# Rework of the kernel's start: load order, layer-norm and projection interleaving, meta-token timing, and a split-precision first key projection

A Trainium2 kernel in Tile, reviewed for correctness before it was run.

## The reference

~~~python
import math
import jax, jax.numpy as jnp
from jax import lax
import numpy as np
D_MODEL = 1024
BATCH = 1
SEQ = 512
DEPTH = 1
N_META = 16
BLOCK_Q = 128
DIFF_HEADS = 8
DIFF_HEAD_DIM = 64
DIFF_V_DIM = 2 * DIFF_HEAD_DIM
DIFF_QK = DIFF_HEADS * 2 * DIFF_HEAD_DIM
DIFF_WIDTH = DIFF_HEADS * DIFF_V_DIM
SB_HEADS = 16
SB_HEAD_DIM = 64
SB_WIDTH = SB_HEADS * SB_HEAD_DIM
IN_SIZES = [DIFF_QK, DIFF_QK, DIFF_WIDTH, DIFF_WIDTH,
            SB_WIDTH, SB_WIDTH, SB_WIDTH, SB_WIDTH,
            D_MODEL, D_MODEL]
IN_OFFSETS = [int(v) for v in np.cumsum(IN_SIZES)[:-1]]
N_IN = int(sum(IN_SIZES))
DN_ALPHA = (2.0 * DEPTH) ** 0.25
DN_BETA = (8.0 * DEPTH) ** -0.25
LN_EPS = 1e-5
RMS_EPS = 1e-5
kernel_name = 'hybrid_diffattn_stickbreaking_gated_merge'
def layer_norm(x, g, b):
    xf = x.astype(jnp.float32)
    mu = jnp.mean(xf, axis=-1, keepdims=True)
    var = jnp.mean(jnp.square(xf - mu), axis=-1, keepdims=True)
    return ((xf - mu) * lax.rsqrt(var + LN_EPS) * g.astype(jnp.float32) + b.astype(jnp.float32)).astype(x.dtype)
def rms_norm(x, g):
    xf = x.astype(jnp.float32)
    y = xf * lax.rsqrt(jnp.mean(jnp.square(xf), axis=-1, keepdims=True) + RMS_EPS)
    return (y * g.astype(jnp.float32)).astype(x.dtype)
def block_bounds(total_len):
    bounds = [(0, N_META)]
    for t0 in range(N_META, total_len, BLOCK_Q):
        bounds.append((t0, min(t0 + BLOCK_Q, total_len)))
    return bounds
def diff_attn_block(q, k, v, q_pos, slopes, lam):
    k_pos = jnp.arange(k.shape[3])
    dist = (q_pos[:, None] - k_pos[None, :])
    s = jnp.einsum('bhcqd,bhckd->bhcqk', q, k).astype(jnp.float32) * (DIFF_HEAD_DIM ** -0.5)
    alibi = -slopes[:, None, None] * dist.astype(jnp.float32)[None]
    s = jnp.where(dist >= 0, s + alibi[None, :, None], -jnp.inf)
    p = jax.nn.softmax(s, axis=-1)
    a = p[:, :, 0] - lam * p[:, :, 1]
    return jnp.einsum('bhqk,bhkd->bhqd', a.astype(v.dtype), v)
def stick_breaking_block(q, k, v, q_pos):
    k_pos = jnp.arange(k.shape[2])
    before = k_pos[None, :] < q_pos[:, None]
    z = jnp.einsum('bhqd,bhkd->bhqk', q, k).astype(jnp.float32) * (SB_HEAD_DIM ** -0.5)
    log_keep = jnp.where(before, jax.nn.log_sigmoid(-z), 0.0)
    suffix = lax.cumsum(log_keep, axis=3, reverse=True) - log_keep
    a = jnp.where(before, jnp.exp(jax.nn.log_sigmoid(z) + suffix), 0.0)
    return jnp.einsum('bhqk,bhkd->bhqd', a.astype(v.dtype), v)
def setup_inputs(seed: int = 0) -> dict:
    key = jax.random.key(seed)
    ks = jax.random.split(key, 14)
    f32 = jnp.float32
    x = jax.random.normal(ks[0], (BATCH, SEQ, D_MODEL), f32)
    meta_tokens = jax.random.normal(ks[1], (N_META, D_MODEL), f32)
    emb_ln_g = 1.0 + 0.02 * jax.random.normal(ks[2], (D_MODEL,), f32)
    emb_ln_b = 0.02 * jax.random.normal(ks[3], (D_MODEL,), f32)
    col_scale = np.concatenate([np.full((n,), DN_BETA if i in (2, 6) else 1.0, np.float32)
                                for i, n in enumerate(IN_SIZES)])
    w_in = jax.random.normal(ks[4], (DEPTH, D_MODEL, N_IN), f32) * (D_MODEL ** -0.5) * jnp.asarray(col_scale)
    b_gate = 0.01 * jax.random.normal(ks[5], (DEPTH, 2, D_MODEL), f32)
    diff_lambda = 0.1 * jax.random.normal(ks[6], (DEPTH, 4, DIFF_HEAD_DIM), f32)
    diff_subln_g = 1.0 + 0.02 * jax.random.normal(ks[7], (DEPTH, DIFF_V_DIM), f32)
    w_br_diff = jax.random.normal(ks[8], (DEPTH, DIFF_WIDTH, D_MODEL), f32) * (DIFF_WIDTH ** -0.5) * DN_BETA
    w_br_sb = jax.random.normal(ks[9], (DEPTH, SB_WIDTH, D_MODEL), f32) * (SB_WIDTH ** -0.5) * DN_BETA
    w_out = jax.random.normal(ks[10], (DEPTH, D_MODEL, D_MODEL), f32) * (D_MODEL ** -0.5) * DN_BETA
    ln_g = 1.0 + 0.02 * jax.random.normal(ks[11], (DEPTH, D_MODEL), f32)
    ln_b = 0.02 * jax.random.normal(ks[12], (DEPTH, D_MODEL), f32)
    return {'x': x, 'meta_tokens': meta_tokens, 'emb_ln_g': emb_ln_g, 'emb_ln_b': emb_ln_b,
            'w_in': w_in, 'b_gate': b_gate, 'diff_lambda': diff_lambda, 'diff_subln_g': diff_subln_g,
            'w_br_diff': w_br_diff, 'w_br_sb': w_br_sb, 'w_out': w_out, 'ln_g': ln_g, 'ln_b': ln_b}
def reference(x, meta_tokens, emb_ln_g, emb_ln_b, w_in, b_gate, diff_lambda, diff_subln_g,
              w_br_diff, w_br_sb, w_out, ln_g, ln_b):
    B = x.shape[0]
    meta = jnp.broadcast_to(meta_tokens.astype(x.dtype)[None], (B, N_META, D_MODEL))
    h = jnp.concatenate([meta, x], axis=1)
    L = h.shape[1]
    h = layer_norm(h, emb_ln_g, emb_ln_b)
    bounds = block_bounds(L)
    slopes = 2.0 ** (-8.0 * jnp.arange(1, DIFF_HEADS + 1, dtype=jnp.float32) / DIFF_HEADS)
    for i in range(DEPTH):
        lam_init = 0.8 - 0.6 * math.exp(-0.3 * i)
        lp = diff_lambda[i].astype(jnp.float32)
        lam = jnp.exp(jnp.sum(lp[0] * lp[1])) - jnp.exp(jnp.sum(lp[2] * lp[3])) + lam_init
        proj = jnp.einsum('bld,dn->bln', h, w_in[i])
        q_d, k_d, v_d, g_d, q_s, k_s, v_s, g_s, m_d, m_s = jnp.split(proj, IN_OFFSETS, axis=-1)
        q_d = q_d.reshape(B, L, DIFF_HEADS, 2, DIFF_HEAD_DIM).transpose(0, 2, 3, 1, 4)
        k_d = k_d.reshape(B, L, DIFF_HEADS, 2, DIFF_HEAD_DIM).transpose(0, 2, 3, 1, 4)
        v_d = v_d.reshape(B, L, DIFF_HEADS, DIFF_V_DIM).transpose(0, 2, 1, 3)
        q_s = q_s.reshape(B, L, SB_HEADS, SB_HEAD_DIM).transpose(0, 2, 1, 3)
        k_s = k_s.reshape(B, L, SB_HEADS, SB_HEAD_DIM).transpose(0, 2, 1, 3)
        v_s = v_s.reshape(B, L, SB_HEADS, SB_HEAD_DIM).transpose(0, 2, 1, 3)
        outs_d, outs_s = [], []
        for (t0, t1) in bounds:
            q_pos = jnp.arange(t0, t1)
            outs_d.append(diff_attn_block(q_d[:, :, :, t0:t1], k_d[:, :, :, :t1], v_d[:, :, :t1],
                                          q_pos, slopes, lam))
            outs_s.append(stick_breaking_block(q_s[:, :, t0:t1], k_s[:, :, :t1], v_s[:, :, :t1], q_pos))
        y_d = jnp.concatenate(outs_d, axis=2)
        y_s = jnp.concatenate(outs_s, axis=2)
        y_d = rms_norm(y_d, diff_subln_g[i]) * (1.0 - lam_init)
        y_d = y_d.transpose(0, 2, 1, 3).reshape(B, L, DIFF_WIDTH)
        y_s = y_s.transpose(0, 2, 1, 3).reshape(B, L, SB_WIDTH)
        br_d = jnp.einsum('blw,wd->bld', y_d * jax.nn.silu(g_d), w_br_diff[i])
        br_s = jnp.einsum('blw,wd->bld', y_s * jax.nn.silu(g_s), w_br_sb[i])
        merged = jax.nn.sigmoid(m_d + b_gate[i, 0]) * br_d + jax.nn.sigmoid(m_s + b_gate[i, 1]) * br_s
        y = jnp.einsum('bld,de->ble', merged, w_out[i])
        h = layer_norm(DN_ALPHA * h + y, ln_g[i], ln_b[i])
    return h[:, N_META:].astype(x.dtype)
_drawn_inputs = setup_inputs
def setup_inputs(seed=0):
    import zlib
    import numpy as np
    out = dict(_drawn_inputs(seed))
    spreads = {}
    factors = {'meta_tokens': 4.293,
     'emb_ln_g': 2.765,
     'emb_ln_b': 2.734,
     'b_gate': 34.679,
     'diff_lambda': 5.519,
     'diff_subln_g': 34.807,
     'ln_g': 7.984,
     'ln_b': 8.168}
    for name, (base, spread) in spreads.items():
        noise = np.random.default_rng([zlib.crc32(name.encode()), seed]).standard_normal(out[name].shape)
        drawn = base * np.exp(spread * noise) if base else spread * noise
        out[name] = __import__('jax').numpy.asarray(drawn.astype(out[name].dtype))
    for name, factor in factors.items():
        out[name] = (out[name] * factor).astype(out[name].dtype)
    return out
~~~

## The kernel before

This version passed the check below.

~~~python
from contextlib import ExitStack
import concourse.bass as bass
import concourse.tile as tile
from concourse import mybir
from concourse.bass import ds, ts
from concourse.masks import make_identity
from concourse._compat import with_exitstack
F32 = mybir.dt.float32
F32R = mybir.dt.float32r
BF16 = mybir.dt.bfloat16
AF = mybir.ActivationFunctionType
ALU = mybir.AluOpType
PSUM = bass.MemoryType.PSUM
P = 128
D = 1024
KT = D // P
S = 512
M = 16
L = M + S
NB = S // P
H2 = L // 2
EPS = 1e-5
LAM_INIT = 0.8 - 0.6
DN_ALPHA = 2.0 ** 0.25
NKEY = [M + P * (i + 1) for i in range(NB)]
AOFF = [0, 256, 640, 1152]
AW = 1792
ZOFF = [0, 144, 416, 816]
ZW = 1344
COL = dict(qd=0, kd=1024, vd=2048, gd=3072, qs=4096, ks=5120, vs=6144, gs=7168, md=8192, ms=9216)
ORDERED = [mybir.EngineType.PE, mybir.EngineType.DVE, mybir.EngineType.Activation, mybir.EngineType.Pool]
WARM = 14
TD = (0.85, 11.0, 14.5)
QOFF = [0, 96, 224, 352, 480]
LO, HI = slice(0, 64), slice(64, 128)
@with_exitstack
def hybrid_block_kernel(ctx: ExitStack, tc: tile.TileContext, x, meta, emb_g, emb_b, w_in, b_gate,
                        diff_lambda, subln_g, w_br_d, w_br_s, w_out, ln_g, ln_b, out):
    nc = tc.nc
    v, s, g, pe = nc.vector, nc.scalar, nc.gpsimd, nc.tensor
    w_in = w_in[0].rearrange("(k p) n -> p k n", p=P)
    w_br_d = w_br_d[0].rearrange("(k p) n -> p k n", p=P)
    w_br_s = w_br_s[0].rearrange("(k p) n -> p k n", p=P)
    w_out = w_out[0].rearrange("(k p) n -> p k n", p=P)
    const = ctx.enter_context(tc.tile_pool(name="const", bufs=1))
    hpool = ctx.enter_context(tc.tile_pool(name="hT", bufs=1))
    wpool = ctx.enter_context(tc.tile_pool(name="w", bufs=3))
    ypool = ctx.enter_context(tc.tile_pool(name="y", bufs=1))
    gpool = ctx.enter_context(tc.tile_pool(name="g", bufs=6))
    early = ExitStack()
    apool = early.enter_context(tc.tile_pool(name="a", bufs=3))
    pj = ctx.enter_context(tc.tile_pool(name="pj", bufs=3, space=PSUM))
    psc = ctx.enter_context(tc.tile_pool(name="psc", bufs=2, space=PSUM))
    ptp = ctx.enter_context(tc.tile_pool(name="ptp", bufs=2, space=PSUM))
    pav = ctx.enter_context(tc.tile_pool(name="pav", bufs=1, space=PSUM))
    UNITS = [("d", h) for h in range(8)] + [("s", p) for p in range(8)]
    seq = [("qd", 0), ("qd", 1), ("kd", 0), ("vd", 0)]
    for u, (kind, n) in enumerate(UNITS):
        if u + 1 < len(UNITS):
            seq += [(x + UNITS[u + 1][0], UNITS[u + 1][1]) for x in "kv"]
            if u + 2 < len(UNITS):
                seq.append(("q" + UNITS[u + 2][0], UNITS[u + 2][1]))
            if kind == "s":
                seq += [("gd", n), ("gs", n)]
    seq += [("gd", 7), ("md", 0), ("ms", 0), ("md", 1), ("gs", 7)]
    MERGE = [[(1, 1), (0, 2), (1, 2)]] + [[(0, j + 2), (1, j + 2)] for j in range(1, 6)] + [[], []]
    for j in range(8):
        seq += [("m" + "ds"[c], i) for c, i in MERGE[j]]
        seq += [("bd", j), ("bs", j)]
    raws, split = [], []
    raw0 = ypool.tile([P, 4, KT, P], F32, tag="ys", name="raw0")
    AHEAD = 2
    def load(n):
        while len(raws) < min(n, len(seq)):
            kind, i = seq[len(raws)]
            src, c = {"bd": (w_br_d, i * P), "bs": (w_br_s, i * P)}.get(kind) or (w_in, COL[kind] + i * P)
            n0 = len(raws)
            raw = raw0[:, n0] if n0 < 4 else wpool.tile([P, KT, P], F32, tag="raw", name="raw", bufs=3)
            nc.sync.dma_start(raw, src[:, :, c:c + P])
            raws.append(raw)
    def hi(n, half):
        if half == 0:
            assert len(split) == n
            split.append([wpool.tile([P, KT, P], F32R, tag=w, name=w) for w in ("wh", "wl")])
        o = ts(half, 4)
        s.copy(split[n][0][:, o, :], raws[n][:, o, :])
    def lo(n, half, eng=v):
        o = ts(half, 4)
        wh, wl = split[n]
        eng.tensor_tensor(wl[:, o, :], raws[n][:, o, :], wh[:, o, :].bitcast(F32), op=ALU.subtract)
    def prep(n, half):
        load(n + 2)
        if n < len(seq):
            hi(n, half)
            lo(n, half)
    state = {"n": 0}
    def weights(kind, i):
        n = state["n"]
        assert seq[n] == (kind, i), (seq[n], kind, i)
        state["n"] += 1
        return n, *split[n]
    start = ExitStack()
    sp = start.enter_context(tc.tile_pool(name="start", bufs=1))
    rp = start.enter_context(tc.tile_pool(name="startr", bufs=2))
    rows = sp.tile([16, P], F32, name="rows")
    nc.scalar.dma_start(rows[0:8], emb_g.rearrange("(k p) -> k p", p=P))
    nc.scalar.dma_start(rows[8:16], emb_b.rearrange("(k p) -> k p", p=P))
    s.preload_act_table_set("natural_log_exp_and_others")
    xts = [sp.tile([P, D], F32, name=f"xt{i}") for i in range(NB)]
    xns = [sp.tile([P, D], F32, name=f"xn{i}") for i in range(NB)]
    mt = sp.tile([P, D], F32, name="mt")[:M]
    small = sp.tile([P, 512], F32, name="small")
    rows2, lamb = small[:17, :P], small[:, P:P + 256].rearrange("p (a d) -> p a d", a=4)
    for o in (ts(0, 512), ts(1, 512)):
        nc.sync.dma_start(xts[0][:, o], x[0, ts(0, P), o])
    nc.sync.dma_start(xts[1], x[0, ts(1, P), :])
    load(1)
    nc.sync.dma_start(xts[2], x[0, ts(2, P), :])
    load(2)
    nc.sync.dma_start(xts[3], x[0, ts(3, P), :])
    nc.sync.dma_start(mt, meta)
    nc.sync.dma_start(rows2[0:16], b_gate[0].rearrange("a (k p) -> (a k) p", p=P))
    nc.sync.dma_start(rows2[16:17], subln_g)
    load(4)
    nc.sync.dma_start(lamb, diff_lambda[0].rearrange("a d -> (a d)").partition_broadcast(P))
    load(6)
    idents = const.tile([P, 192], F32, name="idents")
    ident, turned = idents[:, 32:32 + P], idents[:, :P]
    make_identity(nc, ident)
    g.tensor_copy(idents[:, :32], ident[:, 96:])
    negone = const.tile([P, 1], F32, name="negone")
    g.memset(negone, -1.0)
    neghalf = const.tile([P, 1], F32, name="neghalf")
    g.memset(neghalf, -0.5)
    epsr = const.tile([P, 1], F32, name="epsr")
    g.memset(epsr, EPS)
    ones = sp.tile([P, P], F32, name="ones")
    g.memset(ones, 1.0 / P)
    onesm = const.tile([P, P], F32R, name="onesm")
    v.tensor_copy(onesm, ones)
    cols = const.tile([P, 33], F32, name="cols")
    g08 = const.tile([P, 1], F32, name="g08")
    nlam = const.tile([P, 1], F32, name="nlam")
    xmv = const.tile([P, NB, 2], F32, name="xmv")
    xrs = const.tile([P, NB], F32, name="xrs")
    hTh = hpool.tile([P, KT, 48 + L], F32R, tag="hTh", name="hTh")[:, :, 48:]
    hTl = hpool.tile([P, KT, 48 + L], F32R, tag="hTl", name="hTl")[:, :, 48:]
    neg = const.tile([P, M + P], F32, name="neg")
    g.memset(neg, 0.0)
    g.affine_select(neg, neg, pattern=[[-1, M + P]], compare_op=ALU.is_gt, fill=-1e30, base=M, channel_multiplier=1)
    def rstd_of(pool, var, rs, n):
        e = pool.tile([P, 1], F32, tag="lne", name="lne")
        g.tensor_tensor(e[:n], var, epsr[:n], op=ALU.add)
        g.tensor_tensor(rs, e[:n], neghalf[:n], op=ALU.pow)
    first = len(nc.cur_bb.bb.instructions)
    warm = pj.tile([P, 512], F32, tag="pj", name="warm")[:, :P]
    def fill(count):
        for n in range(count):
            pe.matmul(warm, ident, ident, start=True, stop=True)
    fill(WARM)
    av0 = pav.tile([P, 512], F32, tag="av", name="cp")
    pe.transpose(av0[:, :16], rows, ident[:16, :16])
    mmv = sp.tile([M, 2], F32, name="mmv")
    mrs = sp.tile([M, 1], F32, name="mrs")
    mn = sp.tile([M, D], F32, name="mn")
    stt, nmr = {}, {}
    def stats(i, c):
        if c == 0:
            stt[i] = rp.tile([P, 2, 6], F32, tag="lnst", name="lnst", bufs=5)
        xt, n = (xts[i], P) if i < NB else (mt, M)
        v.bn_stats(stt[i][:n, c, :], xt[:, ts(c, 512)])
    def rstd(i, shift=False):
        mv, rs, n = (xmv[:, i, :], xrs[:, i:i + 1], P) if i < NB else (mmv, mrs, M)
        v.bn_aggr(mv, stt[i][:n])
        rstd_of(rp, mv[:, 1:2], rs, n)
        if shift:
            nmr[i] = rp.tile([P, 1], F32, tag="nmr", name="nmr")
            g.tensor_tensor(nmr[i], mv[:, 0:1], negone, op=ALU.mult)
            g.tensor_tensor(nmr[i], nmr[i], rs, op=ALU.mult)
    def norm_s(i, o):
        s.activation(xns[i][:, o], xts[i][:, o], AF.Identity, scale=xrs[:, i:i + 1], bias=nmr[i])
    def norm_v(i, o):
        v.tensor_scalar(xns[i][:, o], xts[i][:, o], xmv[:, i, 0:1], xrs[:, i:i + 1], op0=ALU.subtract, op1=ALU.mult)
    def turn(i, tps, ks=range(KT)):
        for k in ks:
            pe.transpose(tps[k // 2][:, ts(2 * (k % 2) + i % 2, P)], xns[i][:, ts(k, P)], ident)
    A0 = [[apool.tile([P, S], F32R, tag=f"A{c}", name=f"A{c}") for c in range(2)] for n in range(2)]
    HEADS = ((0, LO, HI), (1, HI, LO))
    def q_hi(n):
        for c, own, _ in HEADS:
            s.activation(A0[n][c][own], pss[n][own], AF.Copy, scale=0.125)
    def q_lo(n):
        for c, own, oth in HEADS:
            a = A0[n][c]
            v.scalar_tensor_tensor(a[oth], pss[n][own], 0.125, a[own].bitcast(F32), op0=ALU.mult, op1=ALU.subtract)
    def banks(*of):
        return [pool.tile([P, 512], F32, tag=tag, name="bank") for pool, tag in of]
    PJ, SC, TP, AV = (pj, "pj"), (psc, "sc"), (ptp, "tp"), (pav, "av")
    X0, X1 = ts(0, 512), ts(1, 512)
    state["n"] = 2
    split += [None] * 3
    hF = ypool.tile([P, KT, L], F32, tag="yd", name="hF")
    tps = [banks(SC, SC, TP, TP), banks(AV)]
    pss = banks(PJ, PJ)
    tm = None
    def scaled(b, k, eng=s):
        o, i = hF[:, k, ds(M + P * b, P)], tps[b // 2][k // 2][:, ts(2 * (k % 2) + b % 2, P)]
        if eng is s:
            s.activation(o, i, AF.Identity, scale=cols[:, k:k + 1], bias=cols[:, 8 + k:9 + k])
        else:
            v.tensor_scalar(o, i, cols[:, k:k + 1], cols[:, 8 + k:9 + k], op0=ALU.mult, op1=ALU.add)
    def query(n, o, w, k):
        pe.matmul(pss[n][:, ds(o, w)], raws[n][:, k, :], hF[:, k, ds(M + o, w)], start=(k == 0), stop=(k == KT - 1))
    HALF = slice(0, M + 256), slice(M + 256, L)
    def high(half, k, copy):
        copy(hTh[:, k, HALF[half]], hF[:, k, HALF[half]])
    def low(half, k):
        o = HALF[half]
        v.tensor_tensor(hTl[:, k, o], hF[:, k, o], hTh[:, k, o].bitcast(F32), op=ALU.subtract)
    def norms(i):
        norm_v(i, X0)
        norm_v(i, X1)
    def stat(i):
        stats(i, 0)
        stats(i, 1)
        rstd(i, shift=(i == 0))
    def norm0():
        norm_v(0, X0)
        norm_s(0, X1)
        s.copy(cols[:, :16], av0[:, :16])
    def mnorm():
        v.tensor_scalar(mn, mt, mmv[:, 0:1], mrs, op0=ALU.subtract, op1=ALU.mult)
    def mturn():
        nonlocal tm
        tm, = banks(TP)
        for j in range(KT):
            pe.transpose(tm[:, ts(j, M)], mn[:, ts(j, P)], ident[:M, :M])
        pe.transpose(tm[:, 128:145], rows2, ident[:17, :17])
    def meta():
        o = hF[:, :, :M]
        tmv = tm[:, :KT * M].rearrange("p (k m) -> p k m", k=KT)
        v.tensor_tensor(o, tmv, cols[:, 0:8].unsqueeze(2).to_broadcast([P, KT, M]), op=ALU.mult)
        v.tensor_tensor(o, o, cols[:, 8:16].unsqueeze(2).to_broadcast([P, KT, M]), op=ALU.add)
        s.copy(cols[:, 16:33], tm[:, 128:145])
    def more_banks():
        tps[1] += banks(SC, SC, TP)
    steps = dict(a=scaled, d=lambda b, k: scaled(b, k, v), x=lambda b, k: query(0, P * b, P, k),
                 y=lambda h, k: query(1, 256 * h, 256, k), s=lambda h, k: high(h, k, s.copy),
                 h=lambda h, k: high(h, k, v.tensor_copy), l=low, N=norms, S=stat)
    steps["t"] = lambda i, j: turn(i, tps[i // 2], range(2 * j, 2 * j + 2))
    steps["F"] = fill
    steps["H"], steps["L"] = hi, lo
    words = dict(norm0=norm0, mnorm=mnorm, mturn=mturn, meta=meta, more=more_banks,
                 m0=lambda: stats(4, 0), m1=lambda: stats(4, 1), mr=lambda: rstd(4))
    def order(text):
        for step in text.split():
            if step in words:
                words[step]()
            else:
                steps[step[0]](*map(int, step[1:]))
    order("""S0 norm0 t00 t01 t02 t03 S1 F4 a00 a01 a02 a03 a04 a05 d06 d07 x00 x01 x02 x03 N1 t10 t11 x04 x05 x06 x07 t12 t13
             a10 a11 a12 a13 a14 a15 a16 a17 S2 m0 N2 S3 m1 mr
             x10 y00 x11 y01 x12 y02 x13 y03 t20 more t21 t22 t23 x14 y04 x15 y05 x16 y06 x17 y07
             a20 a21 a22 a23 a24 a25 a26 a27 x20 x21 x22 x23 N3 mnorm t30 t31 t32 t33 x24 x25 x26 x27 mturn meta
             a30 a31 a32 a33 a34 a35 a36 a37 x30 x31 x32 x33 x34 x35 x36 x37
             h00 h01 h02 h03 l00 l01 l02 l03 h04 h05 h06 h07 l04 l05 l06 l07""")
    q_hi(0)
    q_lo(0)
    def between():
        order("y10 y11 y12 y13 y14 y15 y16 y17 s10 s11 s12 s13 l10 l11 l12 l13 s14 s15 s16 s17 l14 l15 l16 l17")
    def then():
        for half in range(2):
            hi(3, half)
            lo(3, half)
        q_hi(1)
        q_lo(1)
    s.mul(g08, cols[:, 32:33], 1.0 - LAM_INIT)
    lsum = sp.tile([P, 2], F32, name="lsum")
    lscr = sp.tile([P, 64], F32, name="lscr")
    for c in range(2):
        v.tensor_tensor_reduce(lscr, lamb[:, 2 * c, :], lamb[:, 2 * c + 1, :], 1.0, 0.0, ALU.mult, ALU.add,
                               lsum[:, c:c + 1])
    lexp = sp.tile([P, 2], F32, name="lexp")
    s.activation(lexp, lsum, AF.Exp)
    v.tensor_scalar(nlam, lexp[:, 1:2], lexp[:, 0:1], -LAM_INIT, op0=ALU.subtract, op1=ALU.add)
    start.close()
    def proj_tok(res, kind, i, hh=hTh, hl=hTl, o=M):
        n, wh, wl = weights(kind, i)
        ps = pj.tile([P, 512], F32, tag="pj", name="ps")
        for k in range(KT):
            if k == 0 or k == 4:
                prep(n + AHEAD, k // 4)
            pe.matmul(ps, wh[:, k, :], hh[:, k, o:], start=(k == 0), stop=False)
            pe.matmul(ps, wh[:, k, :], hl[:, k, o:], start=False, stop=False)
            pe.matmul(ps, wl[:, k, :], hh[:, k, o:], start=False, stop=(k == KT - 1))
            if k < KT - 1:
                yield 0.64
        res.append(ps)
    def proj_pos(res, kind, i):
        if n0 := state["n"] == 2:
            state["n"] += 1
        else:
            n, wh, wl = weights(kind, i)
        for c in range(2):
            ps = pj.tile([P, 512], F32, tag="pj", name="ps")
            if not n0:
                prep(n + AHEAD, c)
            for k in range(KT):
                if n0:
                    pe.matmul(ps[:, :H2], raws[2][:, k, :], hF[:, k, ts(c, H2)], start=(k == 0), stop=(k == KT - 1))
                for m, (a, b) in enumerate(() if n0 else ((wh, hTh), (wh, hTl), (wl, hTh))):
                    pe.matmul(ps[:, :H2], a[:, k, :], b[:, k, ts(c, H2)], start=(k == 0 and m == 0),
                              stop=(k == KT - 1 and m == 2))
                if k < KT - 1:
                    yield 0.33
            res.append(ps)
            if c == 0:
                yield 0.33
    def gate(n, j, y):
        res = []
        yield from proj_tok(res, "g" + n, j)
        sg = gpool.tile([P, S], F32, tag="sg", name="sg")
        s.activation(sg, res[0], AF.Sigmoid)
        v.tensor_tensor(sg, res[0], sg, op=ALU.mult)
        g.tensor_tensor(y[:, j, :], sg, y[:, j, :], op=ALU.mult)
        yield 0.64
    sm = {}
    def merge_gate(c, j):
        res = []
        yield from proj_tok(res, "m" + "ds"[c], j)
        t = gpool.tile([P, S], F32, tag="sg", name=f"sm{c}")
        s.activation(t, res[0], AF.Sigmoid, bias=cols[:, 16 + 8 * c + j:17 + 8 * c + j])
        sm[c, j] = t
        yield 0.64
    def run(proj, steps=()):
        steps, now = sorted(steps, key=lambda x: x[0]), 0.0
        for part in proj:
            for dt in part:
                now += dt
                while steps and steps[0][0] <= now:
                    steps.pop(0)[1]()
        for _, step in steps:
            step()
    with tc.tile_pool(name="att", bufs=1) as ap:
        apads = []
        for n in range(2):
            a = ap.tile([P, AW], F32, name=f"apad{n}")
            for i in range(NB):
                g.memset(a[:, AOFF[i] + NKEY[i]:(AOFF + [AW])[i + 1]], 0.0)
            apads.append(a)
        tails = {}
        for n in ("d", 0, 1):
            tails[n] = (ap.tile([P, P], F32R, name=f"v4{n}"), ap.tile([P, 32], F32R, name=f"a4{n}"))
            for t in tails[n]:
                g.memset(t.bitcast(F32), 0.0)
        def stage_q(unit, kind, n):
            res = []
            yield from proj_tok(res, "q" + kind, n)
            ps = res[0]
            A = [apool.tile([P, S], F32R, tag=f"A{c}", name=f"A{c}") for c in range(2)]
            for c, own, oth in ((0, LO, HI), (1, HI, LO)):
                s.activation(A[c][own], ps[own], AF.Copy, scale=0.125)
                v.scalar_tensor_tensor(A[c][oth], ps[own], 0.125, A[c][own].bitcast(F32), op0=ALU.mult,
                                       op1=ALU.subtract)
            unit["A"] = A
            yield 0.64
        def stage_k(unit, kind, n):
            pss = []
            proj = proj_pos(pss, "k" + kind, n)
            K = [ap.tile([P, 2, L], F32R, tag=f"k{c}", name=f"k{c}", bufs=2) for c in range(2)]
            for m in range(2):
                while len(pss) == m:
                    yield next(proj, 0.33)
                o = ts(m, H2)
                for c, own, oth in ((0, LO, HI), (1, HI, LO)):
                    ps = pss[m][own, :H2]
                    s.copy(K[c][own, 0, o], ps)
                    v.tensor_tensor(K[c][own, 1, o], ps, K[c][own, 0, o].bitcast(F32), op=ALU.subtract)
                    s.copy(K[c][oth, 0, o], ps)
                    v.tensor_copy(K[c][oth, 1, o], K[c][own, 1, o].bitcast(F32))
            unit["K"] = K
        def stage_v(unit, kind, n):
            pss = []
            proj = proj_pos(pss, "v" + kind, n)
            vT = ap.tile([P, L], F32, tag="vT", name="vT")
            for m in range(2):
                while len(pss) == m:
                    yield next(proj, 0.33)
                s.copy(vT[:, ts(m, H2)], pss[m][:, :H2])
            unit["vT"] = vT
        def values(unit, kind):
            vT = unit["vT"]
            tv = ptp.tile([P, 512], F32, tag="tp", name="tv")
            for j in range(4):
                pe.transpose(tv[:, ts(j, P)], vT[:, ts(j, P)], ident)
            tvv = tv.rearrange("p (j d) -> p j d", j=4)
            V = [ap.tile([P, 4, P], F32R, tag=f"v{c}", name=f"V{c}") for c in range(2)]
            t4 = ptp.tile([P, 512], F32, tag="tp", name="t4")[:M, :P]
            pe.transpose(t4, vT[:, 512:528], ident)
            if kind == "d":
                s.copy(V[0][:, :3, :], tvv[:, :3, :])
                v.tensor_tensor(V[1][:, :3, :], tvv[:, :3, :], V[0][:, :3, :].bitcast(F32), op=ALU.subtract)
                vf = ap.tile([P, P], F32, tag="vf", name="vf")
                s.copy(vf, tvv[:, 3, :])
                v4 = tails["d"][0]
                s.copy(v4[:M], t4)
                s.copy(v4[32:32 + M], t4)
                v.tensor_tensor(v4[64:64 + M], t4, v4[:M].bitcast(F32), op=ALU.subtract)
                unit["V"] = V, vf
            else:
                for c, own, oth in ((0, LO, HI), (1, HI, LO)):
                    src = tvv[:, :, own]
                    s.copy(V[c][:, :, own], src)
                    v.tensor_tensor(V[c][:, :, oth], src, V[c][:, :, own].bitcast(F32), op=ALU.subtract)
                    v4 = tails[c][0]
                    s.copy(v4[:M, own], t4[:, own])
                    s.copy(v4[32:32 + M, own], t4[:, own])
                    v.tensor_tensor(v4[:M, oth], t4[:, own], v4[:M, own].bitcast(F32), op=ALU.subtract)
                unit["V"] = V
        def logits(A, K, i):
            nk, q = NKEY[i], A[:, ts(i, P)]
            if 2 * nk <= 512:
                ps = psc.tile([P, 512], F32, tag="sc", name="sc")
                pe.matmul(ps[:, :2 * nk].rearrange("p (a n) -> p a n", a=2), q, K[:, :, :nk], start=True, stop=True)
                yield ps, 0, nk, ps[:, nk:2 * nk]
                return
            for k0, n in [(0, nk)] if nk <= 512 else [(0, H2), (H2, H2)]:
                ps = psc.tile([P, 512], F32, tag="sc", name="sc")
                for m in range(2):
                    pe.matmul(ps[:, :n], q, K[:, m, k0:k0 + n], start=(m == 0), stop=(m == 1))
                yield ps, k0, n, None
        def with_lo(lo, b, t):
            if lo is None:
                return b
            v.tensor_tensor(t, lo, b, op=ALU.add)
            return t
        def transposed(ta, a, head):
            def full(t, o, i, j):
                pe.transpose(t[:, o:o + P], a[:, AOFF[i] + j * P:AOFF[i] + (j + 1) * P], ident)
            def strip(t, o, i, rot=True):
                c = AOFF[i] + (i + 1) * P
                pe.transpose(t[:, ds(o if rot else o - 96, P)], a[:, c:c + P], turned if rot else ident)
            def split(t, w, n, o=0):
                h = ap.tile([P, w], F32R, tag=f"ah{n}", name=f"ah{n}")
                l = ap.tile([P, w], F32R, tag=f"al{n}", name=f"al{n}")
                s.copy(h, t[:, o:o + w])
                v.tensor_tensor(l, t[:, o:o + w], h.bitcast(F32), op=ALU.subtract)
                return h, l
            def part0():
                t0 = ptp.tile([P, 512], F32, tag="tp", name="t0")
                for i in range(4):
                    full(t0, i * P, i, 0)
                ta[0] = split(t0, 512, 0)
            def part1():
                t1 = ptp.tile([P, 512], F32, tag="tp", name="t1")
                strip(t1, 0, 0)
                strip(t1, 416, 3, rot=False)
                for i in range(1, 4):
                    full(t1, 32 + (i - 1) * P, i, 1)
                ta[1] = split(t1, 416, 1)
                a4, t4 = tails[head][1], t1[:M, 416:448]
                s.copy(a4[:M], t4)
                if head == "d":
                    s.copy(a4[64:64 + M], t4)
                v.tensor_tensor(a4[32:32 + M], t4, a4[:M].bitcast(F32), op=ALU.subtract)
            def part2():
                t2 = ptp.tile([P, 512], F32, tag="tp", name="t2")
                strip(t2, 0, 1)
                for i in range(2, 4):
                    full(t2, 32 + (i - 2) * P, i, 2)
                strip(t2, 288, 2)
                full(t2, 320, 3, 3)
                ta[2] = split(t2, 288, 2)
                if head == "d":
                    ta[3] = ap.tile([P, 160], F32, tag="ah3", name="af3")
                    s.copy(ta[3], t2[:, 288:448])
                else:
                    ta[3] = split(t2, 160, 3, 288)
            return [part0, part1, part2]
        biases = []
        def d_scores(unit, h):
            K = unit["K"]
            A = unit["A"]
            bias = ap.tile([P, L], F32, tag="bias", name="bias", bufs=2)
            if h == 0:
                g.iota(bias, pattern=[[-1, L]], base=400, channel_multiplier=1, allow_small_or_imprecise_dtypes=True)
                g.affine_select(bias, bias, pattern=[[-1, L]], compare_op=ALU.is_ge, fill=1e30, base=400,
                                channel_multiplier=1)
            g.tensor_scalar(bias, biases[-1] if h else bias, 0.5 if h else -0.5, None, op0=ALU.mult)
            biases.append(bias)
            a = apads[h % 2]
            E = [ap.tile([P, ZW], F32, tag=f"e{c}", name=f"e{c}", bufs=2) for c in range(2)]
            mn = ap.tile([P, NB, 2, 2], F32, tag="mn", name="mn", bufs=2)
            zs = ap.tile([P, NB, 2], F32, tag="zs", name="zs", bufs=2)
            rz = ap.tile([P, NB, 2], F32, tag="rz", name="rz", bufs=2)
            for i in reversed(range(NB)):
                nk = NKEY[i]
                e = [E[c][:, ZOFF[i]:ZOFF[i] + nk] for c in range(2)]
                for c in range(2):
                    m = mn[:, i, c, :]
                    for n, (ps, k0, use, lo) in enumerate(logits(A[c], K[c], i)):
                        if n == 1:
                            yield
                        b0 = 384 - P * i + k0
                        t = with_lo(lo, bias[:, b0:b0 + use], e[c][:, k0:k0 + use])
                        v.tensor_tensor_reduce(e[c][:, k0:k0 + use], ps[:, :use], t, -1.0, 3e38, ALU.add, ALU.min,
                                               m[:, n:n + 1])
                    if nk > 512:
                        v.tensor_tensor(m[:, 0:1], m[:, 0:1], m[:, 1:2], op=ALU.min)
                    s.activation(e[c], e[c], AF.Exp, scale=-1.0, bias=m[:, 0:1], accum_out=zs[:, i, c:c + 1])
                    if c == 0:
                        yield
                r = rz[:, i, :]
                v.reciprocal(r, zs[:, i, :])
                v.tensor_scalar(r[:, 1:2], r[:, 1:2], nlam, None, op0=ALU.mult)
                v.tensor_scalar(e[0], e[0], r[:, 0:1], None, op0=ALU.mult)
                v.scalar_tensor_tensor(a[:, AOFF[i]:AOFF[i] + nk], e[1], r[:, 1:2], e[0], op0=ALU.mult, op1=ALU.add)
                yield
        def d_values(unit, ta):
            (vh, vl), vf = unit["V"]
            v4, a4 = tails["d"]
            av = pav.tile([P, 512], F32, tag="av", name="av")
            unit["av"] = av
            pe.matmul(av, vh[:, 0, :], ta[0][0], start=True, stop=False)
            pe.matmul(av[:, QOFF[3]:], vf, ta[3], start=False, stop=False)
            pe.matmul(av[:, QOFF[4]:], v4, a4, start=False, stop=False)
            for j in range(1, 3):
                o = av[:, QOFF[j]:]
                pe.matmul(o, vh[:, j, :], ta[j][0], start=False, stop=False)
                pe.matmul(o, vh[:, j, :], ta[j][1], start=False, stop=False)
                pe.matmul(o, vl[:, j, :], ta[j][0], start=False, stop=False)
            pe.matmul(av, vh[:, 0, :], ta[0][1], start=False, stop=False)
            pe.matmul(av, vl[:, 0, :], ta[0][0], start=False, stop=True)
            sq = ap.tile([P, S], F32, tag="sq", name="sq")
            s.activation(sq, av, AF.Square)
            sqh = gpool.tile([P, S], F32R, tag="sg", name="sqh")
            sql = gpool.tile([P, S], F32R, tag="sg", name="sql")
            s.copy(sqh, sq)
            g.tensor_tensor(sql, sq, sqh.bitcast(F32), op=ALU.subtract)
            unit["sq"] = sqh, sql
        def d_norm(unit, h):
            av, sq = unit["av"], unit["sq"]
            ms = ptp.tile([P, 512], F32, tag="tp", name="ms")
            pe.matmul(ms, onesm, sq[0], start=True, stop=False)
            pe.matmul(ms, onesm, sq[1], start=False, stop=True)
            r = ap.tile([P, S], F32, tag="sq", name="r")
            s.activation(r, ms, AF.Ln, bias=epsr)
            s.activation(r, r, AF.Exp, scale=-0.5)
            v.scalar_tensor_tensor(ydT[:, h, :], av, g08, r, op0=ALU.mult, op1=ALU.mult)
        def s_scores(unit, c):
            K = unit["K"]
            A = unit["A"]
            a = apads[c]
            sg = ap.tile([P, ZW], F32, tag="e0", name="sgm", bufs=2)
            om = ap.tile([P, ZW], F32, tag="e1", name="om", bufs=2)
            for i in reversed(range(NB)):
                nk, z0 = NKEY[i], ZOFF[i]
                for n, (ps, k0, use, lo) in enumerate(logits(A[c], K[c], i)):
                    if n == 1:
                        yield
                    if k0 + use == nk:
                        w = P if lo is None else use
                        v.tensor_tensor(ps[:, use - w:use], ps[:, use - w:use], with_lo(lo, neg[:, M + P - w:], om[:, ds(z0, w)]),
                                        op=ALU.add)
                    o = ds(z0 + k0, use)
                    s.activation(om[:, o], ps[:, :use], AF.Sigmoid, scale=-1.0)
                    s.activation(sg[:, o], ps[:, :use], AF.Sigmoid)
                rev = om[:, z0:z0 + nk][:, ::-1]
                v.tensor_tensor_scan(rev, rev, rev, 1.0, ALU.mult, ALU.min)
                v.tensor_tensor(a[:, ds(AOFF[i], nk - 1)], sg[:, ds(z0, nk - 1)], om[:, ds(z0 + 1, nk - 1)],
                                op=ALU.mult)
                yield
        def s_values(unit, c, p, ta):
            V = unit["V"]
            v4, a4 = tails[c]
            own, oth = ((LO, HI), (HI, LO))[c]
            av = pav.tile([P, 512], F32, tag="av", name="av")
            pe.matmul(av, V[c][:, 0, :], ta[0][0], start=True, stop=False)
            pe.matmul(av[:, QOFF[4]:], v4, a4, start=False, stop=False)
            for j in range(1, 4):
                o = av[:, QOFF[j]:]
                pe.matmul(o, V[c][:, j, :], ta[j][0], start=False, stop=False)
                pe.matmul(o, V[c][:, j, :], ta[j][1], start=False, stop=False)
            pe.matmul(av, V[c][:, 0, :], ta[0][1], start=False, stop=True)
            half = ap.tile([P, S], F32, tag="sq", name="half")
            s.copy(half[own], av[oth])
            v.tensor_tensor(ysT[own, p, :], av[own], half[own], op=ALU.add)
        def keys_values(unit, kind, n):
            return [stage_k(unit, kind, n), stage_v(unit, kind, n)]
        def spread(gen, t0, dt, count):
            return [(t0 + dt * m, lambda: next(gen)) for m in range(count)]
        units = [{} for _ in UNITS]
        for n in range(2):
            units[n]["A"] = A0[n]
        run([stage_k(units[0], *UNITS[0])], [(2.6, between), (2.7, then)])
        for half in range(2):
            prep(4, half)
        run([stage_v(units[0], *UNITS[0])])
        ydT = ypool.tile([P, 8, S], F32, tag="yd", name="ydT")
        ysT = ypool.tile([P, 8, S], F32, tag="ys", name="ysT")
        before = {}
        for ins in nc.cur_bb.bb.instructions[first:]:
            if ins.engine in ORDERED:
                if ins.engine in before:
                    tc.add_manual_dep(ins, before[ins.engine].name,
                                      mybir.DependencyInfo(mybir.DependencyClass.NoSync, mybir.DependencyReason.DATA),
                                      reason="order of the start")
                before[ins.engine] = ins
        pending = []
        for u, (kind, n) in enumerate(UNITS):
            unit = units[u]
            last = u + 1 == len(UNITS)
            proj = [] if last else keys_values(units[u + 1], *UNITS[u + 1])
            if u + 2 < len(UNITS):
                proj.append(stage_q(units[u + 2], *UNITS[u + 2]))
            steps = pending + [(0.6, lambda unit=unit: values(unit, kind))]
            pending = []
            if kind == "d":
                ta = {}
                steps += spread(d_scores(unit, n), 0.0, TD[0], 10)
                parts = transposed(ta, apads[n % 2], "d")
                steps += [(TD[1] + 0.7 * m, f) for m, f in enumerate(parts)]
                steps.append((TD[2], lambda: d_values(unit, ta)))
                pending = [(3.0 if n < 7 else 1.0, lambda unit=unit, n=n: d_norm(unit, n))]
            else:
                if n == 0:
                    for a in apads:
                        for i in range(NB):
                            g.memset(a[:, ds(AOFF[i] + NKEY[i] - 1, 1)], 0.0)
                if last:
                    proj += [gate("d", n, ydT), merge_gate(0, 0), merge_gate(1, 0), merge_gate(0, 1), gate("s", n, ysT)]
                else:
                    proj += [gate("d", n, ydT), gate("s", n, ysT)]
                for c in range(2):
                    ta = {}
                    steps += spread(s_scores(unit, c), 4.4 * c + (2.0 if n == 0 and c == 0 else 0.0), 0.85, 5)
                    parts = transposed(ta, apads[c], c)
                    steps += [(7.0 + 6.5 * c + 0.7 * m, f) for m, f in enumerate(parts)]
                    steps.append((10.5 + 6.5 * c, lambda c=c, ta=ta: s_values(unit, c, n, ta)))
            run(proj, steps)
    early.close()
    lp = ctx.enter_context(tc.tile_pool(name="late", bufs=1))
    lr = ctx.enter_context(tc.tile_pool(name="later", bufs=2))
    G = {}
    for n, y in (("d", ydT), ("s", ysT)):
        gh = lp.tile([P, KT, S], F32R, tag=f"gh{n}", name=f"gh{n}")
        gl = lp.tile([P, KT, S], F32R, tag=f"gl{n}", name=f"gl{n}")
        for j in range(8):
            s.copy(gh[:, j, :], y[:, j, :])
            v.tensor_tensor(gl[:, j, :], y[:, j, :], gh[:, j, :].bitcast(F32), op=ALU.subtract)
        G[n] = gh, gl
    MH = ypool.tile([P, KT, S], F32R, tag="yd", name="mh")
    ML = ypool.tile([P, KT, S], F32R, tag="ys", name="ml")
    for j in range(8):
        run([merge_gate(c, i) for c, i in MERGE[j]])
        t = [sm.pop((c, j)) for c in range(2)]
        for c, n in enumerate("ds"):
            res = []
            run([proj_tok(res, "b" + n, j, *G[n], o=0)])
            v.tensor_tensor(t[c], res[0], t[c], op=ALU.mult)
        g.tensor_tensor(t[0], t[0], t[1], op=ALU.add)
        s.copy(MH[:, j, :], t[0])
        v.tensor_tensor(ML[:, j, :], t[0], MH[:, j, :].bitcast(F32), op=ALU.subtract)
    vec = {}
    for name, src in (("eg", emb_g), ("eb", emb_b)):
        vec[name] = lp.tile([P, D], F32, name=name)
        nc.scalar.dma_start(vec[name], src.partition_broadcast(P))
    hrs = []
    for t in range(NB):
        hr = lr.tile([P, D], F32, tag="hr", name="hr", bufs=3)
        nc.scalar.dma_start(hr, x[0, ts(t, P), :])
        v.scalar_tensor_tensor(hr, hr, xmv[:, t, 0:1], vec["eg"], op0=ALU.subtract, op1=ALU.mult)
        v.scalar_tensor_tensor(hr, hr, xrs[:, t:t + 1], vec["eb"], op0=ALU.mult, op1=ALU.add)
        hrs.append(hr)
    WO = [(hpool.tile([P, KT, 512], F32R, tag="hTh", name="wo0h"),
           hpool.tile([P, KT, 512], F32R, tag="hTl", name="wo0l")),
          (lp.tile([P, KT, 512], F32R, tag="ghd", name="wo1h"),
           lp.tile([P, KT, 512], F32R, tag="gld", name="wo1l"))]
    for c in range(2):
        for k in range(0, KT, 2):
            raw = wpool.tile([P, 2, 512], F32, tag="raw", name="rawo", bufs=3)
            nc.sync.dma_start(raw, w_out[:, k:k + 2, ts(c, 512)])
            s.copy(WO[c][0][:, k:k + 2, :], raw)
            v.tensor_tensor(WO[c][1][:, k:k + 2, :], raw, WO[c][0][:, k:k + 2, :].bitcast(F32), op=ALU.subtract)
    lgb = lp.tile([P, 2, 4, 512], F32, tag="ghs", name="lgb").rearrange("p a b n -> p a (b n)")[:, :, :D]
    nc.scalar.dma_start(lgb[:, 0, :], ln_g[0].partition_broadcast(P))
    nc.scalar.dma_start(lgb[:, 1, :], ln_b[0].partition_broadcast(P))
    for t in range(NB):
        hr = hrs[t]
        last = t == NB - 1
        parts = [(0, 512), (512, 256), (768, 256)] if last else [(0, 512), (512, 512)]
        st = lr.tile([P, 4, 6], F32, tag="fst", name="fst")
        for o, w in parts:
            c, r = o // 512, ds(o % 512, w)
            ps = pj.tile([P, 512], F32, tag="pj", name="pso")[:, :w]
            for k in range(KT):
                mh, ml = MH[:, k, ts(t, P)], ML[:, k, ts(t, P)]
                wh, wl = WO[c][0][:, k, r], WO[c][1][:, k, r]
                pe.matmul(ps, mh, wh, start=(k == 0), stop=False)
                pe.matmul(ps, mh, wl, start=False, stop=False)
                pe.matmul(ps, ml, wh, start=False, stop=(k == KT - 1))
            v.scalar_tensor_tensor(hr[:, ds(o, w)], hr[:, ds(o, w)], DN_ALPHA, ps, op0=ALU.mult, op1=ALU.add)
            w = 256 if last else 512
            for n in range(o // w, o // w + (2 if last and o == 0 else 1)):
                v.bn_stats(st[:, n, :], hr[:, ts(n, w)])
        mv = lr.tile([P, 2], F32, tag="fmv", name="fmv")
        rs = lr.tile([P, 1], F32, tag="frs", name="frs")
        v.bn_aggr(mv, st[:, :4 if last else 2])
        rstd_of(lr, mv[:, 1:2], rs, P)
        def shift(o, w):
            o = ds(o, w)
            v.scalar_tensor_tensor(hr[:, o], hr[:, o], mv[:, 0:1], lgb[:, 0, o], op0=ALU.subtract, op1=ALU.mult)
        def scale(o, w):
            o = ds(o, w)
            v.scalar_tensor_tensor(hr[:, o], hr[:, o], rs, lgb[:, 1, o], op0=ALU.mult, op1=ALU.add)
        shift(0, 512)
        if last:
            o = ds(768, 256)
            shift(768, 256)
            s.mul(hr[:, o], hr[:, o], rs)
            g.tensor_tensor(hr[:, o], hr[:, o], lgb[:, 1, o], op=ALU.add)
        scale(0, 512)
        shift(512, 256 if last else 512)
        scale(512, 256 if last else 512)
        for c in range(2):
            nc.sync.dma_start(out[0, ts(t, P), ts(c, 512)], hr[:, ts(c, 512)])
_INS = ['x', 'meta_tokens', 'emb_ln_g', 'emb_ln_b', 'w_in', 'b_gate', 'diff_lambda', 'diff_subln_g', 'w_br_diff',
        'w_br_sb', 'w_out', 'ln_g', 'ln_b']
_OUTS = [((1, 512, 1024), 'float32')]
def kernel(**inputs):
    import numpy as _np
    import concourse.bacc as _bacc
    import concourse.tile as _tile
    from concourse import mybir as _mybir
    from concourse.bass_utils import run_bass_kernel_spmd as _run
    nc = _bacc.Bacc("TRN2", target_bir_lowering=False, num_devices=1)
    arrays, args = {}, []
    for name in _INS:
        a = _np.ascontiguousarray(inputs[name])
        arrays[f"in_{name}_dram"] = a
        args.append(nc.dram_tensor(f"in_{name}_dram", a.shape, _mybir.dt.from_np(a.dtype), kind="ExternalInput").ap())
    for i, (shape, dtype) in enumerate(_OUTS):
        dt = _mybir.dt.from_np(_np.dtype(dtype))
        args.append(nc.dram_tensor(f"out_{i}_dram", shape, dt, kind="ExternalOutput").ap())
    with _tile.TileContext(nc, schedule_with_timeline_sim=True) as tc:
        hybrid_block_kernel(tc, *args)
    r = _run(nc, [arrays], core_ids=[0])
    got = tuple(r.results[0][f"out_{i}_dram"] for i in range(len(_OUTS)))
    return got[0]
~~~

## The change

The start is rearranged so that the PE waits less before the attention loop. The meta tokens and the third weight block load earlier, their statistics and normalisation move forward, and the scaled meta columns are written later, when the vector engine has room. The second query projection now finishes before the keys begin. The first key projection then uses the same high/low float32r split as the later projections, in place of plain fp32 matmuls on `hF`.

~~~diff
--- before.py
+++ after.py
@@ -113,13 +113,14 @@
     rows2, lamb = small[:17, :P], small[:, P:P + 256].rearrange("p (a d) -> p a d", a=4)
     for o in (ts(0, 512), ts(1, 512)):
         nc.sync.dma_start(xts[0][:, o], x[0, ts(0, P), o])
     nc.sync.dma_start(xts[1], x[0, ts(1, P), :])
+    nc.sync.dma_start(mt, meta)
     load(1)
     nc.sync.dma_start(xts[2], x[0, ts(2, P), :])
     load(2)
     nc.sync.dma_start(xts[3], x[0, ts(3, P), :])
-    nc.sync.dma_start(mt, meta)
+    load(3)
     nc.sync.dma_start(rows2[0:16], b_gate[0].rearrange("a (k p) -> (a k) p", p=P))
     nc.sync.dma_start(rows2[16:17], subln_g)
     load(4)
     nc.sync.dma_start(lamb, diff_lambda[0].rearrange("a d -> (a d)").partition_broadcast(P))
@@ -197,9 +198,9 @@
         return [pool.tile([P, 512], F32, tag=tag, name="bank") for pool, tag in of]
     PJ, SC, TP, AV = (pj, "pj"), (psc, "sc"), (ptp, "tp"), (pav, "av")
     X0, X1 = ts(0, 512), ts(1, 512)
     state["n"] = 2
-    split += [None] * 3
+    split += [None] * 2
     hF = ypool.tile([P, KT, L], F32, tag="yd", name="hF")
     tps = [banks(SC, SC, TP, TP), banks(AV)]
     pss = banks(PJ, PJ)
     tm = None
@@ -257,22 +258,19 @@
             if step in words:
                 words[step]()
             else:
                 steps[step[0]](*map(int, step[1:]))
-    order("""S0 norm0 t00 t01 t02 t03 S1 F4 a00 a01 a02 a03 a04 a05 d06 d07 x00 x01 x02 x03 N1 t10 t11 x04 x05 x06 x07 t12 t13
-             a10 a11 a12 a13 a14 a15 a16 a17 S2 m0 N2 S3 m1 mr
+    order("""S0 norm0 t00 t01 t02 t03 S1 F2 a00 a01 a02 a03 a04 a05 d06 d07 x00 x01 x02 x03 N1 t10 t11 x04 x05 x06 x07 t12 t13
+             a10 a11 a12 a13 a14 a15 a16 a17 S2 m0 m1 mr N2 S3 mnorm
              x10 y00 x11 y01 x12 y02 x13 y03 t20 more t21 t22 t23 x14 y04 x15 y05 x16 y06 x17 y07
-             a20 a21 a22 a23 a24 a25 a26 a27 x20 x21 x22 x23 N3 mnorm t30 t31 t32 t33 x24 x25 x26 x27 mturn meta
-             a30 a31 a32 a33 a34 a35 a36 a37 x30 x31 x32 x33 x34 x35 x36 x37
-             h00 h01 h02 h03 l00 l01 l02 l03 h04 h05 h06 h07 l04 l05 l06 l07""")
+             a20 a21 a22 a23 a24 a25 a26 a27 x20 x21 x22 x23 N3 t30 t31 t32 t33 x24 x25 x26 x27 mturn
+             a30 a31 a32 a33 a34 a35 a36 a37 x30 x31 x32 x33 x34 x35 x36 x37 y10 y11 y12 y13 y14 y15 y16 y17
+             h00 h01 h02 h03 l00 l01 l02 l03 meta h04 h05 h06 h07 l04 l05 l06 l07 H20 L20 H21 L21
+             s10 s11 s12 s13 l10 l11 l12 l13 s14 s15 s16 s17 l14 l15 l16 l17""")
     q_hi(0)
     q_lo(0)
-    def between():
-        order("y10 y11 y12 y13 y14 y15 y16 y17 s10 s11 s12 s13 l10 l11 l12 l13 s14 s15 s16 s17 l14 l15 l16 l17")
     def then():
-        for half in range(2):
-            hi(3, half)
-            lo(3, half)
+        order("H30 L30 H31 L31")
         q_hi(1)
         q_lo(1)
     s.mul(g08, cols[:, 32:33], 1.0 - LAM_INIT)
     lsum = sp.tile([P, 2], F32, name="lsum")
@@ -296,20 +294,15 @@
             if k < KT - 1:
                 yield 0.64
         res.append(ps)
     def proj_pos(res, kind, i):
-        if n0 := state["n"] == 2:
-            state["n"] += 1
-        else:
-            n, wh, wl = weights(kind, i)
+        n, wh, wl = weights(kind, i)
         for c in range(2):
             ps = pj.tile([P, 512], F32, tag="pj", name="ps")
-            if not n0:
+            if n > 2:
                 prep(n + AHEAD, c)
             for k in range(KT):
-                if n0:
-                    pe.matmul(ps[:, :H2], raws[2][:, k, :], hF[:, k, ts(c, H2)], start=(k == 0), stop=(k == KT - 1))
-                for m, (a, b) in enumerate(() if n0 else ((wh, hTh), (wh, hTl), (wl, hTh))):
+                for m, (a, b) in enumerate(((wh, hTh), (wh, hTl), (wl, hTh))):
                     pe.matmul(ps[:, :H2], a[:, k, :], b[:, k, ts(c, H2)], start=(k == 0 and m == 0),
                               stop=(k == KT - 1 and m == 2))
                 if k < KT - 1:
                     yield 0.33
@@ -591,9 +584,9 @@
             return [(t0 + dt * m, lambda: next(gen)) for m in range(count)]
         units = [{} for _ in UNITS]
         for n in range(2):
             units[n]["A"] = A0[n]
-        run([stage_k(units[0], *UNITS[0])], [(2.6, between), (2.7, then)])
+        run([stage_k(units[0], *UNITS[0])], [(2.7, then)])
         for half in range(2):
             prep(4, half)
         run([stage_v(units[0], *UNITS[0])])
         ydT = ypool.tile([P, 8, S], F32, tag="yd", name="ydT")
~~~

## The check

The check is the build for the chip, then a run in the instruction-level simulator with its race detector on. The run must end, and the outputs must be finite and agree with the reference within bounds. The ways it can end:

A. it passes
B. a data race: two accesses to the same memory (SBUF, PSUM or DRAM) that nothing orders, a PSUM bank conflict among them
C. a semaphore race: a wait that different increments can meet, or an increment or clear that is not ordered with a wait and can change what the wait sees
D. deadlock or hang: instructions wait on each other for ever, whether the build finds the cycle, the simulator stops, or the run times out
E. NaN or inf turns up in an output or on the way
F. wrong values: finite, but they differ from the reference by more than the check allows
G. a read of memory that was never written or still holds another tile's data, or an access out of bounds
H. the build refuses the kernel: no space, an operand or instruction that the hardware rules do not allow, or a check of the builder such as low-precision accumulation
I. the chip stops the program with an error

## The review, before the run

**Meta columns of `hF` (least trusted).**
- `hF` is [P, 8, 528], the first tile of tag "yd", and nothing memsets it.
- `scaled` writes only `hF[:, k, ds(M + P * b, P)]`, which is columns 16 to 527. Columns 0 to 15 have one writer, `meta()`, through `o = hF[:, :, :M]`.
- Their readers are `high(0, k)` and `low(0, k)`. Both use `HALF[0] = slice(0, M + 256)`, which is columns 0 to 271.
- The old order ran `mturn meta` before any `h0x`. The new order is `h00 h01 h02 h03 l00 l01 l02 l03 meta h04 ...`.
- For k = 0..3, eight DVE instructions therefore read 16 columns per partition that nothing has written.
- Tile cannot repair this. Dependencies follow program order, so the later `meta` becomes a write-after-read behind `h00`–`l03`. All of these, and the two meta multiply/add instructions, are on DVE, which the manual chain also keeps in program order.
- Nothing later refreshes `hTh[:, 0:4, :16]` or `hTl[:, 0:4, :16]`. `s1x`/`l1x` cover only columns 272 to 527, and only k = 4..7 sees valid meta columns.
- With NaN fill, `h00` copies NaN into `hTh`. Key and value projections over `ts(0, H2)` contract over all k, so keys and values 0 to 15 become NaN. Every query attends to those keys.
- No earlier tile held this slot, so the bytes are unwritten rather than stale.

**Query reads of `hF`: safe.** `query` starts at column M. `y1x` reads columns 272 to 527, after `a2x` and `a3x`.

**Weight split bookkeeping: safe.**
- `split += [None] * 2`, then `H20` finds `len(split) == 2`. `H30` finds 3, `prep(4)` finds 4, and `prep(5)` finds 5.
- `weights("kd", 0)` matches `seq[2]`.
- `if n > 2` skips prep only for the first key block.
- `raws[2]` and `raws[3]` are loaded by `load(3)` and `load(4)`.

**`wh`/`wl`, 3 slots: safe.** Blocks 2, 3 and 4 fill them. Block 5 reuses block 2's slot in `stage_v`, after all key matmuls in program order.

**pj, 3 banks: safe.** `warm` and the two `pss` banks come first. The first key bank takes `warm`'s slot, whose last use is `F2`. The second takes `pss[0]`'s, freed by `q_hi(0)`/`q_lo(0)` before `stage_k`. `then` frees `pss[1]` before the value projection needs it.

**psc, ptp, pav: safe.** `more` still follows every read of `tps[0]`. `tm` is the fourth ptp tile and takes the bank of `tps[0][3]`, which is drained by then. Holding `tm` until the late `meta` blocks nothing, because `values` comes later. `av0` is drained in `norm0` before `t20`.

**Manual chain and deadlock: safe.** The per-engine order is program order. Every data or slot wait checked points backwards, so no cycle appears.

**PSUM accumulation: safe.** `y10` opens its group in `pss[1]` after `y07` closes. Clearing the written-bits keeps the finished half's data, as the Trainium skill's PSUM page states.

**Meta statistics: safe.** `m0 m1 mr` precede `mnorm`, and the `mt` DMA is issued earlier. The `lnst` tag has five buffers for five tiles.

**`cols[:, 16:33]`: safe.** It is written in `meta`, before `g08` and the merge gates read it.

**Second half of `hTh`/`hTl`: safe.** `s1x`/`l1x` now precede `stage_k`, whose second pass reads columns 264 to 527.

**Numerics: safe apart from the above.** Three float32r products replace plain fp32 for the first key block, as in the later projections.

The build has no reason to refuse: shapes and dtypes match existing uses, and `hF` as a whole already has writers. The failure should come in simulation, at `h00`. The remaining doubt is whether it is named as a read of unwritten memory or as the NaN that the read delivers.

A 2%, B 1%, C 0.5%, D 2%, E 41%, F 2%, G 50%, H 1%, I 0.5%.

Forecast: G.

## The result

The version read memory that it had not written, or went out of bounds.

~~~text
RuntimeError: Attempt to read data for sbuf tensor hF_175 (id: 41) accessed memory that's partially uninitialized
~~~

## The repair

A later version passed the same check. Against the failing version:

~~~diff
--- before.py
+++ after.py
@@ -262,9 +262,9 @@
     order("""S0 norm0 t00 t01 t02 t03 S1 F2 a00 a01 a02 a03 a04 a05 d06 d07 x00 x01 x02 x03 N1 t10 t11 x04 x05 x06 x07 t12 t13
              a10 a11 a12 a13 a14 a15 a16 a17 S2 m0 m1 mr N2 S3 mnorm
              x10 y00 x11 y01 x12 y02 x13 y03 t20 more t21 t22 t23 x14 y04 x15 y05 x16 y06 x17 y07
-             a20 a21 a22 a23 a24 a25 a26 a27 x20 x21 x22 x23 N3 t30 t31 t32 t33 x24 x25 x26 x27 mturn
+             a20 a21 a22 a23 a24 a25 a26 a27 mturn x20 x21 x22 x23 N3 t30 t31 t32 t33 x24 x25 x26 x27 meta
              a30 a31 a32 a33 a34 a35 a36 a37 x30 x31 x32 x33 x34 x35 x36 x37 y10 y11 y12 y13 y14 y15 y16 y17
-             h00 h01 h02 h03 l00 l01 l02 l03 meta h04 h05 h06 h07 l04 l05 l06 l07 H20 L20 H21 L21
+             h00 h01 h02 h03 l00 l01 l02 l03 h04 h05 h06 h07 l04 l05 l06 l07 H20 L20 H21 L21
              s10 s11 s12 s13 l10 l11 l12 l13 s14 s15 s16 s17 l14 l15 l16 l17""")
     q_hi(0)
     q_lo(0)
~~~

## Why

**The fault.** `hF` is allocated by `hF = ypool.tile([P, KT, L], F32, tag="yd", name="hF")`, and nothing fills it in advance. It has two writers.

- `scaled` writes `hF[:, k, ds(M + P * b, P)]`. For b = 0..3 and M = 16 this is columns 16 to 527 of each k.
- `meta()` writes columns 0 to 15 through `o = hF[:, :, :M]`, for all eight k at once.

Apart from the add inside `meta()` itself, the readers of columns 0 to 15 are `high(0, k)` and `low(0, k)`. Both take `HALF[0]`, which is `slice(0, M + 256)`, columns 0 to 271. The `query` steps start at column M and never touch the meta columns.

In the version that passed before, `mturn meta` stood ahead of `a30`, and so ahead of `h00`. The change placed `meta` after the first eight `h`/`l` steps: `h00 h01 h02 h03 l00 l01 l02 l03 meta h04 ...`.

**How the message comes about.** `h00` is a `v.tensor_copy` of `hF[:, 0, 0:272]`. Of its 272 columns, 256 were written by `scaled` and 16 had no writer yet. That fits "partially uninitialized" on `hF_175`.

Tile derives dependencies from the order in which the code issues instructions. A write issued after a read gives a write-after-read edge, so `meta` must wait for those reads. The order chain over `nc.cur_bb.bb.instructions[first:]` also keeps the Vector instructions in program order, and the `h0`, `l0` and multiply/add steps of `meta` are all Vector instructions. The late write therefore cannot come before the read.

The message does not name the reading instruction. `h00` is deduced as the first in code order to touch unwritten columns.

**Consequence beyond the checker.** For k = 0..3 nothing recomputes `hTh[:, k, :16]` or `hTl[:, k, :16]`, since `s1x` and `l1x` cover columns 272 to 527. The meta tokens would enter every later key and value projection with half of their contraction blocks undefined.

**The repair.** One change removes the fault: `meta` moves from between `l03` and `h04` to just after `x27`, ahead of `a30` and all `h0x`. The multiply and add in `meta` then precede the reads and become true read-after-write dependencies. This is a cure, because the values read are now the normalised meta columns, and the version passed the comparison with the reference.

The same lines also move `mturn` from after `x27` to before `x20`. `mturn` writes only `tm`, and with `mturn` left after `x27`, `meta` could still follow it ahead of `a30`, as in the version before the change. That move has nothing to do with the unwritten read. The smallest repair on this evidence is to move `meta` alone to before `h00` (not run).

The rest of the change is untouched by the repair: the DMA order, `split += [None] * 2`, the `H`/`L` steps, the early `y1x`, and the split-precision first key block. The later version passed with all of it in place, so none of it was at fault.

**Not settled.** The text does not show which read the simulator stopped on.

## On a chip

Yes, by the code: `h00`–`l03` would take whatever bytes stood in those columns, and nothing recomputes that part of `hTh` and `hTl`, so the keys and values of the 16 meta tokens would be built on undefined data. No run shows what an unwritten SBUF byte holds on a chip, so whether the result is NaN or finite and wrong is open; nothing shown suggests that the chip itself would report an error.

## The review in hindsight

The review named the fault, the lines and the letter. What decided it was listing the writers of `hF` by column range, finding that columns 0 to 15 have "one writer, `meta()`", and comparing its new place with `h00`–`l03`. It then closed the way out by noting that "Dependencies follow program order", so the late write is a write-after-read and not a missing wait.

Its forecast left 41% on NaN against 50% on the unwritten read. The tool's message settles that in favour of the read: the run stopped at the access to `hF`, not at a NaN further on.

Its findings of "safe" on the weight bookkeeping, the `pj` banks and the second key half agree with the run of the later version. The repaired version passed and differs only in where `mturn` and `meta` stand.

## What to carry to other kernels

When a change reorders a scripted list of steps, write down for each buffer which columns each step writes and which each step reads, and check that every range has its writer earlier in the list. Take special care where one tile has several writers and a reader whose slice spans them all: here `HALF[0]` covered both the `scaled` columns and the `meta` columns. Tile orders a read only after writes issued before it; a write issued later has to wait for the read and cannot supply it.
